# A change to a kernel

A Trainium2 kernel in raw Bass. Each change is traced through the code before it is run; then its result is given, and at the end why.

## The inputs

From the reference program:

~~~python
D_MODEL = 1024
BATCH = 1
SEQ = 256
DEPTH = 2
M_HEADS = 4
M_HEAD_DIM = 128
M_WIDTH = M_HEADS * M_HEAD_DIM
M_CHUNK = 128
CONV_WIDTH = 4
A_HEADS = 8
A_HEAD_DIM = 64
A_WIDTH = A_HEADS * A_HEAD_DIM
MOBA_BLOCK = 256
MOBA_TOPK = 3
Q_CHUNK = 16
REL_BUCKETS = 32
REL_MAX_DIST = 1024
D_FF_DENSE = 2816
N_EXPERTS = 8
TOP_K = 2
D_FF_EXPERT = 3584
N_DENSE = (DEPTH + 1) // 2
N_MOE = DEPTH // 2
EPS = 1e-6
IN_SIZES = (M_WIDTH, M_WIDTH, M_WIDTH, M_WIDTH, M_HEADS, M_HEADS, A_WIDTH, A_WIDTH, A_WIDTH, D_MODEL, D_MODEL)
IN_WIDTH = sum(IN_SIZES)
kernel_name = 'hybrid_mlstm_moba_moe_block'
_drawn_inputs = setup_inputs
def setup_inputs(seed: int = 0) -> dict:
    key = jax.random.key(seed)
    ks = jax.random.split(key, 24)
    f32 = jnp.float32
    def w(k, shape, fan_in):
        return jax.random.normal(k, shape, f32) * (fan_in ** -0.5)
    def gain(k, shape):
        return 1.0 + 0.05 * jax.random.normal(k, shape, f32)
    return {
        'x': jax.random.normal(ks[0], (BATCH, SEQ, D_MODEL), f32),
        'rel_bias': 0.1 * jax.random.normal(ks[1], (REL_BUCKETS, A_HEADS), f32),
        'mix_norm_g': gain(ks[2], (DEPTH, D_MODEL)),
        'w_in': w(ks[3], (DEPTH, D_MODEL, IN_WIDTH), D_MODEL),
        'conv_w': w(ks[4], (DEPTH, CONV_WIDTH, 2 * M_WIDTH), CONV_WIDTH),
        'conv_b': 0.02 * jax.random.normal(ks[5], (DEPTH, 2 * M_WIDTH), f32),
        'igate_b': 0.1 * jax.random.normal(ks[6], (DEPTH, M_HEADS), f32),
        'fgate_b': 3.0 + 3.0 * jax.random.uniform(ks[7], (DEPTH, M_HEADS), f32),
        'mlstm_norm_g': gain(ks[8], (DEPTH, M_WIDTH)),
        'q_norm_g': gain(ks[9], (DEPTH, A_HEAD_DIM)),
        'k_norm_g': gain(ks[10], (DEPTH, A_HEAD_DIM)),
        'w_branch_a': w(ks[11], (DEPTH, M_WIDTH, D_MODEL), M_WIDTH),
        'w_branch_b': w(ks[12], (DEPTH, A_WIDTH, D_MODEL), A_WIDTH),
        'w_out': w(ks[13], (DEPTH, D_MODEL, D_MODEL), D_MODEL),
        'ffn_norm_g': gain(ks[14], (DEPTH, D_MODEL)),
        'dense_w_gate': w(ks[15], (N_DENSE, D_MODEL, D_FF_DENSE), D_MODEL),
        'dense_w_up': w(ks[16], (N_DENSE, D_MODEL, D_FF_DENSE), D_MODEL),
        'dense_w_down': w(ks[17], (N_DENSE, D_FF_DENSE, D_MODEL), D_FF_DENSE),
        'router_w': w(ks[18], (N_MOE, D_MODEL, N_EXPERTS), D_MODEL),
        'expert_w_gate': w(ks[19], (N_MOE, N_EXPERTS, D_MODEL, D_FF_EXPERT), D_MODEL),
        'expert_w_up': w(ks[20], (N_MOE, N_EXPERTS, D_MODEL, D_FF_EXPERT), D_MODEL),
        'expert_w_down': w(ks[21], (N_MOE, N_EXPERTS, D_FF_EXPERT, D_MODEL), D_FF_EXPERT),
    }
def setup_inputs(seed=0):
    import zlib
    import numpy as np
    out = dict(_drawn_inputs(seed))
    spreads = {}
    factors = {'igate_b': 64.0, 'q_norm_g': 4.535, 'k_norm_g': 3.655}
    for name, (base, spread) in spreads.items():
        noise = np.random.default_rng([zlib.crc32(name.encode()), seed]).standard_normal(out[name].shape)
        drawn = base * np.exp(spread * noise) if base else spread * noise
        out[name] = jnp.asarray(drawn.astype(out[name].dtype))
    for name, factor in factors.items():
        out[name] = (out[name] * factor).astype(out[name].dtype)
    return out
~~~

## The kernel

This version passes the check below. Parts that the changes do not touch are left out, as marked.

~~~python
from contextlib import ExitStack
import concourse.bass as bass
from concourse import mybir
F32 = mybir.dt.float32
F32R = mybir.dt.float32r
I32 = mybir.dt.int32
ALU = mybir.AluOpType
ACT = mybir.ActivationFunctionType
AX = mybir.AxisListType.X
P = 128
D = 1024
KT = D // P
S = 256
A = S // P
NL = 2
MH, MD = 4, 128
# ... lines 17 to 20 left out
NE, FE = 8, 3584
EPS = 1e-6
NEG = -1e30
# ... lines 24 to 29 left out
COLS = 512
MIX = 60
FFD = FD // COLS * 12 + 6
FFE = FE // COLS * 12
# ... lines 34 to 38 left out
UNITS = FFE // 2
# ... lines 40 to 51 left out
NARROW = P // 2
# ... lines 53 to 60 left out
R_MIXG, R_FFNG, R_CONVW, R_CONVB, R_MNG, R_QG, R_KG = 0, 16, 32, 96, 112, 120, 122
NVEC = 124
BT = 384
# ... lines 64 to 67 left out
        for kind, cc in (("gate", c), ("up", c), ("down", c - 1)):
# ... lines 69 to 76 left out
ROW, ROWS = FE, 2 * KT
RUN_ROWS = RUN * UNIT // ROW
NARROW_STEPS = ROWS + 2 * (FE // COLS)
WIDE_ROWS = 7 * ROWS // 2
def job_items(narrow):
    order = [("up" if r % 2 else "gate", r // 2) if narrow else ("up" if r // KT else "gate", r % KT) for r in range(ROWS)]
    rows = [(unit, r // RUN_ROWS // 2, r // RUN_ROWS % 2, r % RUN_ROWS, r % RUN_ROWS * ROW, ROW)
            for r, unit in enumerate(order)]
    downs, slots = [], [0, 0]
    for part in ((0, 2), (2, 2), (4, 2), (6, 1), (7, 1), (8, 2), (10, 2), (12, 1), (13, 1)):
# ... lines 87 to 93 left out
    for kind in ("gate", "up"):
# ... lines 95 to 116 left out
def program(nc, x_in, rel_bias, mix_norm_g, w_in, conv_w, conv_b, igate_b, fgate_b, mlstm_norm_g,
            q_norm_g, k_norm_g, w_branch_a, w_branch_b, w_out, ffn_norm_g, dense_gate, dense_up, dense_down,
            router_w, expert_gate, expert_up, expert_down, consts, x_turned, gain_columns, bias_rows, out):
    with ExitStack() as ctx:
        def sb(name, shape, dt=F32):
            return ctx.enter_context(nc.sbuf_tensor(name, shape, dt))
        def sem(name):
            return ctx.enter_context(nc.semaphore(name))
# ... lines 125 to 166 left out
        def mb(name, shape, dt=F32):
            return mix.enter_context(nc.sbuf_tensor(name, shape, dt))
# ... lines 169 to 181 left out
        def fb(name, shape, dt=F32):
            return ffn.enter_context(nc.sbuf_tensor(name, shape, dt))
# ... lines 184 to 190 left out
        def eb(name, shape, dt=F32):
            return moe.enter_context(nc.sbuf_tensor(name, shape, dt))
# ... lines 193 to 201 left out
        y_lo = once_of.enter_context(nc.sbuf_tensor("y_lo", [P, COLS], F32R))
# ... lines 203 to 206 left out
        y_hi = eb("y_hi", [P, D], F32R)
# ... lines 208 to 213 left out
        spread = eb("spread", [P, 2, A, P], F32R)
# ... lines 215 to 251 left out
        pA = ctx.enter_context(nc.psum_tensor("pA", [P, 4, 512], F32))
        pB = ctx.enter_context(nc.psum_tensor("pB", [P, 4, 512], F32))
# ... lines 254 to 271 left out
        B0, B1, B2, B3 = [pA[:, i, :] for i in range(4)]
        B4, B5, B6, B7 = [pB[:, i, :] for i in range(4)]
        def sum_bank(a, half):
            return (B0, B4, B6, B7)[2 * half + a]
# ... lines 276 to 433 left out
        def _(sp):
# ... lines 435 to 494 left out
            def once_free(g, use):
                name, k, units = ONCE[g]
                if use:
                    sp.wait_ge(s["n_used"], units[0] + 1)
# ... lines 499 to 508 left out
            def part_free(j, at_pass, run, at, size):
                owner, before = (j, at_pass - 1) if at_pass else (j - 1, UNITS // RING - 1)
                places = range(at // UNIT, -(-(at + size) // UNIT))
                if owner == 0:
                    sp.wait_ge(s["n_used"], max(first_of_ring[len(ring_of_first) - RING + RUN * run + q] for q in places) + 1)
# ... lines 514 to 520 left out
                else:
# ... lines 522 to 525 left out
                    sp.wait_ge(s["n_used"], UNITS + NARROW_STEPS * (narrow_before(owner) - 1) + last + 1)
            def slot_free(u):
                if ring_of_first[u] < RING:
                    first_free(*RING_SLOTS[ring_of_first[u]])
                else:
                    sp.wait_ge(s["n_used"], first_of_ring[ring_of_first[u] - RING] + 1)
            first_order = first_units()
            def expert(e, j, part=None):
# ... lines 534 to 555 left out
                for u in part or range(UNITS):
                    src, k = first_source(*first_order[u])
                    if in_halves(u):
# ... lines 559 to 564 left out
                        continue
# ... lines 566 to 574 left out
            for layer in range(NL):
                for i, c0 in enumerate(CHUNK_COLS):
                    if layer == 0 and i == 0:
                        first_chunk()
                        residual_and_constants()
                        continue
# ... lines 581 to 595 left out
                    dense()
            expert(0, 0, FIRST_ISSUE)
            rounds = load_pair_count(sp)
            for j in range(1, NE):
                chosen_expert(j)
            with sp.If(rounds > PAIRS):
                for j in range(NE, JOBS):
# ... lines 603 to 608 stand in the diff
            sp.wait_ge(s["stored"], 64)
        @block.gpsimd
        def _(g):
            nc.gpsimd.memset(eps[:], EPS).then_inc(s["pads_ready"], 1)
            nc.gpsimd.memset(one[:], 1.0).then_inc(s["pads_ready"], 1)
            wif = [w_in[layer][:, G0:G0 + 8].rearrange("(k p) n -> p k n", p=P) for layer in range(NL)]
            g.wait_ge(s["first_landed"], 16)
# ... lines 616 to 629 left out
        slot_gate = small[:, 200:202]
        PAIR = P + NARROW
# ... lines 632 to 635 left out
        SS, RSTD, RMS, SS0 = sm(0, A), sm(2, A), sm(4, A), sm(6, A)
# ... lines 637 to 646 left out
        def _(pe):
            mm = nc.tensor.matmul
            def piece(m, work, j=0, between=None, block0=None):
# ... lines 650 to 654 left out
                for g, (o, (lh, ll), cols, first, swap) in enumerate(work):
                    if between and g == between[0]:
                        between[1]()
                    for n, (l, r) in enumerate(((lh, hi), (lh, lo), (ll, hi))):
                        r = r[:, cols[0]:cols[1]]
                        ins = mm(o, r if swap else l, l if swap else r, start=first and n == 0, stop=True,
                                 skip_group_check=True)
# ... lines 662 to 676 left out
            def turn(o, src, first=True):
                return mm(o, src, ident, is_transpose=True, start=first, stop=True, skip_group_check=True)
            pe.wait_ge(s["zeros_ready"], 1)
            def keep_warm(n):
                for i in range(n):
                    mm(B0, g_lo[:, 0, 0:P], g_lo[:, 0, 0:512], start=True, stop=True)
# ... lines 683 to 693 left out
            def narrow(q, wq):
                pe.wait_ge(s["wg_lo_done"], wq)
                for k in range(KT):
                    pe.wait_ge(s["hT_lo_done"], 4 * q + k // 2 + 1)
                    mm(B5[0:16, 0:S], wg[:, k, :], hT_hi[:, k, :], start=(k == 0), stop=True, skip_group_check=True)
                    ins = mm(B5[0:8, 0:S], wg_hi[:, k, :], hT_lo[:, k, :], start=False, stop=True,
                             skip_group_check=True)
                ins.then_inc(s["narrow_psum"], 1)
            def narrow_turns(wq):
                pe.wait_ge(s["narrow_rows"], wq)
                for a in range(A):
                    ins = mm(B5[:, S + 16 * a:S + 16 * a + 16], narrow_sb[:, P * a:P * (a + 1)], ident[0:16, 0:16],
                             is_transpose=True, start=(a == 0), stop=True, skip_group_check=True)
# ... lines 707 to 709 left out
            def mixer(layer):
# ... lines 711 to 744 left out
                pe.wait_ge(s["rstd_ready"], 2 * layer + 1)
# ... lines 746 to 752 left out
                mm(B5[:, 0:8], block_of(TRIU), LF, start=True, stop=True).then_inc(s["cum_psum"], 1)
# ... lines 754 to 762 left out
                mm(B7[:, 0:8], block_of(LAST), ST0, start=True, stop=True).then_inc(s["mulast_psum"], 1)
# ... lines 764 to 818 left out
                def logits(pair):
# ... lines 820 to 823 left out
                    for i in range(2):
                        lanes = slice(AD * i, AD * (i + 1))
                        mm(pB[:, i, 0:P], qaT[lanes, pair, 0:P], kaT[lanes, pair, 0:P], start=True, stop=True,
                           skip_group_check=True)
                    for i in range(2):
                        lanes = slice(AD * i, AD * (i + 1))
                        mm(pB[:, i, P:P + S], qaT[lanes, pair, P:S], kaT[lanes, pair, :], start=False, stop=True,
                           skip_group_check=True).then_inc(s["lg_psum"], 1)
# ... lines 832 to 839 left out
                def weigh(pair):
# ... lines 841 to 844 left out
                    for n, (a, lo, hi) in enumerate(((0, 0, S), (1, P, S))):
                        for i in range(2):
                            h = 2 * pair + i
                            ins = mm(B7[AD * i:AD * (i + 1), c0 + lo:c0 + hi], av[:, a, AD * h:AD * (h + 1)],
                                     PT[i][:, S * n:S * n + hi - lo], start=(pair % 2 == 0 and n == 0), stop=True,
                                     skip_group_check=True)
# ... lines 851 to 988 left out
            mm(B7[:, 8:24], block_of(ONES), sel[:, 0:1, :].broadcast_to([P, 2, NE]), start=False, stop=True,
               skip_group_check=True)
# ... lines 991 to 1016 left out
            def scatter_half(n, a, half, wide):
                pe.wait_ge(s["y_hi_done"], 2 * n + 2)
                pe.wait_ge(s["y_lo_done"], 2 * n + 2)
# ... lines 1020 to 1023 left out
                rows = slice(0, P) if wide else slice(NARROW * half, NARROW * (half + 1))
                mm(B2, spread[rows, 0, a, :], y_hi[rows, cols], start=True, stop=True, skip_group_check=True)
                mm(B2, spread[rows, 0, a, :], (wide_lo if wide else y_lo)[rows, cols], start=False, stop=True,
                   skip_group_check=True).then_inc(s["scatter_psum"], 1)
            def scatter_narrow(n, a, banks, kind=1, start=True):
                pe.wait_ge(s["y_hi_done"], 2 * n + 2)
                for part in range(2):
                    if part:
                        pe.wait_ge(s["y_lo_done"], 2 * n + 2)
                    for half in range(2):
                        rows = slice(NARROW * half, NARROW * (half + 1))
                        ins = mm(banks[half], spread[rows, kind, a, :], (y_lo if part else y_hi)[rows, 0:512],
                                 start=part == 0 and (start or half == 0), stop=True, skip_group_check=True)
                        if part:
                            ins.then_inc(s["scatter_psum"], 1)
            def job(j, w):
                pe.wait_ge(s["n_x_ready"], w + 5)
                pe.wait_ge(s["spread_ready"], j + 1)
                for t, (kind, k, c) in enumerate(pieces):
# ... lines 1043 to 1049 left out
                    if kind == "down" and c == 0:
                        pe.wait_ge(s["aT_lo_done"], T0 + NCX * w + k + 1)
                        if k == 0:
                            pe.wait_ge(s["y_hi_done"], 2 * j)
                            pe.wait_ge(s["y_lo_done"], 2 * j)
# ... lines 1055 to 1071 left out
                    if t == 3:
                        pe.wait_ge(s["y_lo_done"], 2 * j)
# ... lines 1074 to 1081 left out
            def narrow_job(i, j, behind, ahead, w=0):
# ... lines 1083 to 1086 left out
                def gate_or_up(kind, c, k, weights):
                    rows = n_gate(c) if kind == "gate" else n_up(c)
                    return mm(n_bank(c)[rows, :], x_narrow[:, k, :], weights, start=(k == 0), stop=True,
                              skip_group_check=True)
                def column(halves_, at):
                    return halves_[at // 2][:, COLS * (at % 2):COLS * (at % 2 + 1)]
                def gates_ups(name, i):
                    if name == "single":
# ... lines 1095 to 1098 left out
                        ins.then_inc(s["n_used"], 2)
                        return
                    chunks_, per = (FOUR, 1) if name == "four" else (TWO, 2)
                    for kind in ("gate", "up"):
                        halves_ = unit(kind, name, i)
                        for n in range(per):
                            for m, c in enumerate(chunks_):
                                ins = gate_or_up(kind, c, per * i + n, column(halves_, len(chunks_) * n + m))
                        ins.then_inc(s["n_used"], 1)
                def row(kind, k):
# ... lines 1109 to 1111 left out
                    for c in range(NCX):
                        if (kind, k, c) == ("gate", 0, SINGLE) and behind == "wide":
                            pe.wait_ge(s["y_hi_done"], 2 * j)
                            pe.wait_ge(s["y_lo_done"], 2 * j)
# ... lines 1116 to 1122 left out
                    ins.then_inc(s["n_used"], 1)
# ... lines 1124 to 1128 left out
                def down(c):
                    pe.wait_ge(s["n_turned"], TURNS * i + c // 2 + 1)
                    acts = act_narrow[:, c // 2 % 2, :, n_up(c)]
                    for n in range(2):
# ... lines 1133 to 1140 left out
                        for h in range(2):
                            for o in range(2):
                                ins = mm(B2[NARROW * o:NARROW * (o + 1), :], acts[:, 2 * n + h, :],
                                         halves_[h][:, COLS * o:COLS * (o + 1)], start=(c == 0 and n == 0 and h == 0),
                                         stop=True, skip_group_check=True)
                        ins.then_inc(s["n_used"], 1)
# ... lines 1147 to 1181 left out
                if ahead:
                    pe.wait_ge(s["n_turned"], TURNS * i + 3)
                    pe.wait_ge(s["spread_ready"], j + 1)
                    if ahead == "wide":
# ... lines 1186 to 1191 left out
                if not ahead:
                    pe.wait_ge(s["spread_ready"], j + 1)
                    for a in range(A):
                        mm(sum_bank(a, 1), ident, x[:, a, 512:], start=True, stop=True, skip_group_check=True)
                down(4)
                down(5)
                down(6)
# ... lines 1199 to 1206 stand in the diff
            narrow_job(0, 0, None, "narrow")
            narrow_job(1, 1, "narrow", "wide")
            rounds = load_pair_count(pe)
            job(2, 0)
            narrow_job(2, 3, "wide", "wide", 1)
            with pe.Fori(1, rounds) as i:
                job(2 * i + 2, i)
# ... lines 1214 to 1217 left out
        def _(eng):
# ... lines 1219 to 1226 left out
            def split_to(m_end, w=0, j=0):
                while nxt[0] < min(m_end, cap[0]):
# ... lines 1229 to 1233 left out
                    f(like_raw(m, halves_slot(m)[0]), raw_slot(m),
                      ACT.Copy).then_inc(s["w_hi_done"], 1)
# ... lines 1236 to 1239 left out
            def first_rms():
                for a in range(A):
                    eng.wait_ge(s["in_rows_of_x"], 16 * A)
                    link(f(junk_v[:, a, :], x[:, a, :], ACT.Square, accum_out=SS[:, a:a + 1]))
                    f(RMS[:, a:a + 1], SS[:, a:a + 1], ACT.Sqrt, scale=1.0 / D, bias=eps[:]).then_inc(s["rms_ready"], 1)
            def rms_block(a):
                eng.wait_ge(s["x_ready"], 8 + A + a + 1)
                link(f(junk_v[:, a, 512:], x[:, a, 512:], ACT.Square, accum_out=SS[:, a:a + 1]))
                f(RMS[:, a:a + 1], SS[:, a:a + 1], ACT.Sqrt, scale=1.0 / D,
                  bias=SS0[:, a:a + 1]).then_inc(s["rms_ready"], 1)
            def rms_half(q, half):
                for a in range(A):
                    eng.wait_ge(s["x_ready"], 4 * (q - 1) + 2 * half + a + 1)
                    cols = slice(512 * half, 512 * (half + 1))
                    link(f(junk_v[:, a, cols], x[:, a, cols], ACT.Square, accum_out=SS[:, a:a + 1]))
                    if half == 0:
                        ins = f(SS0[:, a:a + 1], SS[:, a:a + 1], ACT.Identity, scale=1.0 / D, bias=eps[:])
                        if a == A - 1:
                            link(ins)
                            f(RMS, SS0, ACT.Sqrt)
                    else:
                        f(RMS[:, a:a + 1], SS[:, a:a + 1], ACT.Sqrt, scale=1.0 / D,
                          bias=SS0[:, a:a + 1]).then_inc(s["rms_ready"], 1)
# ... lines 1263 to 1270 left out
            def part_hi(q, b, g_row):
# ... lines 1272 to 1276 left out
                for i in range(2):
                    k = 2 * b + i
                    ins = f(dst[:, k, :], turned(q, b, i), ACT.Copy, scale=gain(q, g_row + k))
                ins.then_inc(s["hT_hi_done"], 1)
            def first_hi():
                for k, (x_landed, landed, hT_done, w_done) in enumerate(
                        ((s["in_first"], s["in_first_k"], s["first_hi"], s["first_hi"]),
                         (s["in_second"], s["first_landed"], s["hT_hi_done"], s["w_hi_done"]))):
                    cols = slice(COLS * k, COLS * (k + 1))
                    eng.wait_ge(x_landed, 16)
                    f(hT_hi[:, k, :], turned(0, 0, k), ACT.Copy, scale=gain(0, k)).then_inc(hT_done, 1)
                    eng.wait_ge(landed, 16)
                    f(halves_slot(0)[0][:, cols], raw_slot(0)[:, cols], ACT.Copy).then_inc(w_done, 1)
                nxt[0] = 1
            def narrow_hi(n):
# ... lines 1292 to 1294 left out
                f(wg_hi, wg_raw[:], ACT.Copy).then_inc(s["wg_hi_done"], 1)
            def mixer(layer):
# ... lines 1297 to 1308 left out
                eng.wait_ge(s["rstd_ready"], 2 * layer + 1)
                for i in range(2):
                    split_to(m0 + 8 + i + AHEAD)
                    eng.wait_ge(s["conv_evac"], 2 * layer + i + 1)
                    for t in range(4 * i, 4 * i + 4):
                        f(qk[:, t, :], conv_in[:, t, 0:S], ACT.Identity, scale=col(R_CONVW + layer * TAPS * KT + t),
                          bias=col(R_CONVB + layer * KT + t)).then_inc(s["tap_ready"], 1)
                def scaled(dst, banks, func):
                    for a in range(A):
                        ins = f(dst[:, a], banks[:, a, :], func, scale=RSTD[:, a:a + 1])
# ... lines 1319 to 1337 left out
                for a in range(A):
                    eng.wait_ge(s["sT_psum"], A * layer + a + 1)
                    f(sT[:, a], bank_as(pB[:, a, :], MH, P), ACT.Copy).then_inc(s["sT_ready"], 1)
                after(m0 + 23)
                scaled(aqk[:, 1], pA[:, 2:4, :], ACT.Copy)
                eng.wait_ge(s["c_psum"], layer + 1)
                for i in range(2):
                    ins = f(caug[:, 2 * i:2 * i + 2, :], bank_as(pB[:, 2 + i, :], 2, MD + 1), ACT.Copy)
# ... lines 1346 to 1348 left out
                for h in range(MH):
                    o = pB[:, 2 + h // 2, (MD + 1) * (h % 2):(MD + 1) * (h % 2 + 1)]
                    ins = f(st_sb[:, h, :], o, ACT.Copy, scale=EARG[:, h:h + 1])
# ... lines 1352 to 1355 left out
                f(CRMS, CSS, ACT.Sqrt, scale=1.0 / MD, bias=eps[:]).then_inc(s["cell_rms"], 1)
                split_to(m0 + 27 + AHEAD)
                eng.wait_ge(s["qkn_ss"], layer + 1)
                f(QRMS, QSS, ACT.Sqrt, scale=1.0 / AD, bias=eps[:]).then_inc(s["qkn_rms"], 1)
                after(m0 + 27)
                scaled(av, pA[:, 0:2, :], ACT.Copy)
# ... lines 1362 to 1367 left out
                for b in range(2):
                    eng.wait_ge(s["haT_psum"], 2 * layer + b + 1)
                    for i in range(2):
                        h = 2 * b + i
                        ins = f(haT_hi[:, h, :], pB[:, 2 + b, S * i:S * (i + 1)], ACT.Copy,
                                scale=col(R_MNG + MH * layer + h))
# ... lines 1374 to 1376 left out
                for w, (dst, row) in enumerate(((qaT, R_QG), (kaT, R_KG))):
                    eng.wait_ge(s["qaT_psum"], 2 * layer + w + 1)
                    f(dst, pB[:, 2 * w:2 * w + 2, :].rearrange("p b (t c) -> p (b t) c", t=2), ACT.Copy,
                      scale=col(row + layer)).then_inc(s["qaT_ready"], 1)
                split_to(m0 + 35 + AHEAD)
                def heads_hi(b):
                    eng.wait_ge(s["o_psum"], AH // 2 * layer + 2 * b + 2)
                    f(obT_hi[:, 2 * b:2 * b + 2, :], bank_as(B7, 2, S), ACT.Copy).then_inc(s["obT_hi_done"], 1)
                for h in range(AH):
                    n = AH * layer + h
                    eng.wait_ge(s["L_ready"], n + 1)
                    for t, (c0, c1) in enumerate(((0, P), (P, P + S))):
# ... lines 1389 to 1391 left out
                    if h == 3:
                        gate(8, ACT.Copy)
# ... lines 1394 to 1397 left out
                    f(PT[h % 2], B6[:, 0:384], ACT.Copy).then_inc(s["PT_ready"], 1)
# ... lines 1399 to 1407 left out
                for b in range(4):
# ... lines 1409 to 1411 left out
                    f((hT_hi, gT_hi)[layer][:, 2 * b:2 * b + 2, :], bank_as(pA[:, b, :], 2, S), ACT.Copy).then_inc(s["yT_hi"], 1)
# ... lines 1413 to 1418 left out
            turned_in(eng, slice(0, S + KT), s["in_first"])
            turned_in(eng, x_cols(1), s["in_second"])
            eng.wait_ge(s["pads_ready"], 2)
            f(RMS[:, 0:1], one[:], ACT.Sqrt)
            mixer(0)
            ta, en = turns(dense_order), ends(dense_order)
            for t in range(FFD):
                for c, w in enumerate(DENSE_W):
                    if t == en["gate", c]:
# ... lines 1428 to 1430 left out
                        else:
                            eng.wait_ge(s["rstd_ready"], 2)
                        for a in range(A):
                            ins = f(sg[:, a, 0:w], pA[:, a, 0:w], ACT.Silu, scale=RSTD[:, a:a + 1])
                        ins.then_inc(s["silu_done"], 1)
                    if t == ta[c]:
                        after(DN0 + t)
                        for b in range(2):
                            eng.wait_ge(s["aT_psum"], 2 * c + b + 1)
                            k = w // COLS + 1
                            f(aT_hi[:, c % 2, k * b:k * (b + 1), :], bank_as(pA[:, 2 + b, :], k, S),
                              ACT.Copy).then_inc(s["aT_hi_done"], 1)
            after(DN0 + FFD - 4)
            rms_half(2, 0)
            end_parts(2, R_MIXG + KT, DN0 + FFD - 1)
            mixer(1)
            for a in range(A):
                eng.wait_ge(s["xb_psum"], a + 1)
                f(xT[:, a, 0:512], pA[:, 2 + a, :], ACT.Copy).then_inc(s["xb_act"], 1)
            split_to(EX0 + AHEAD - 1)
            for a, n in ((0, 512), (1, 256)):
                rms_block(a)
                eng.wait_ge(s["xb_psum"], A + a + 1)
                f(xT[:, a, 512:512 + n], pA[:, a, 0:n], ACT.Copy).then_inc(s["xb_act"], 1)
            eng.wait_ge(s["rstd_ready"], 4)
            for a in range(A):
                f(xn_v[:, a, :], x[:, a, :], ACT.Copy, scale=RSTD[:, a:a + 1]).then_inc(s["xn_ready"], 1)
            split_to(EX0 + AHEAD)
            eng.wait_ge(s["route_exp"], 1)
            f(REXP, REXP, ACT.Exp).then_inc(s["route_sel"], 1)
            NCX, D0 = len(EXPERT_W), len(DENSE_W)
            T0 = 2 * D0
            def gathered(j):
                for b in range(4):
                    eng.wait_ge(s["gather_psum"], 2 * j + b + 1)
                    for h in range(2):
                        k = 2 * b + h
                        ins = f(jT_hi[:, k, :], pB[:, b, PAIR * h:PAIR * h + P], ACT.Copy,
                                scale=col(R_FFNG + KT + k))
                    ins.then_inc(s["xg_hi_done"], 1)
            def output_rows(j):
                eng.wait_ge(s["scatter_psum"], 4 * j)
                eng.wait_ge(s["spread_ready"], j + 1)
                for half in range(2):
                    f(y_hi[:, 512 * half:512 * (half + 1)], pA[:, 2 + half, :], ACT.Copy, scale=slot_gate[:, 0:1])\
                        .then_inc(s["y_hi_done"], 1)
            def job(j, w):
                cap[0] = EX0 + FFE
                for t in range(FFE):
                    for c in range(NCX):
# ... lines 1481 to 1483 left out
                        if t == TURN_AT[c]:
                            after(EX0 + t, w, j)
                            eng.wait_ge(s["aT_psum"], T0 + NCX * w + c + 1)
                            f(ex_hi[:, c % 2], bank_as(turn_bank(c), 4, P), ACT.Copy).then_inc(s["aT_hi_done"], 1)
# ... lines 1488 to 1490 left out
            def narrow_job(i, j, behind, ahead, w=0):
                for c in range(NCX):
                    last = ("up", "four", KT - 1) if c in FOUR else ("up", "two", 3) if c in TWO else ("up", "single", 1)
                    if not behind:
                        eng.wait_ge(s["n_used"], first_at[last] + 1)
                    elif c != SINGLE:
                        eng.wait_ge(s["n_ups"], (NCX - 1) * w + c + 1)
                    else:
                        eng.wait_ge(s["n_used"], UNITS + NARROW_STEPS * w + ROWS)
# ... lines 1500 to 1503 left out
                if ahead == "wide":
                    gathered(j + 1)
                if ahead == "wide":
                    cap[0] = EX0 + AHEAD
                    split_to(EX0 + AHEAD, w, j + 1)
                eng.wait_ge(s["n_used"], UNITS + NARROW_STEPS * w + NARROW_STEPS if behind else UNITS)
                if behind:
# ... lines 1511 to 1521 stand in the diff
            job(2, 0)
            narrow_job(2, 3, "wide", "wide", 1)
            with eng.Fori(1, rounds) as i:
                job(2 * i + 2, i)
                narrow_job(i + 2, 2 * i + 3, "wide", "wide", i + 1)
            job(2 * rounds + 2, rounds)
            narrow_job(rounds + 2, 2 * rounds + 3, "wide", None, rounds + 1)
        @block.vector
        def _(eng):
            tt, ts, stt = nc.vector.tensor_tensor, nc.vector.tensor_scalar, nc.vector.scalar_tensor_tensor
# ... lines 1532 to 1548 left out
            def rstd(q):
                eng.wait_ge(s["rms_ready"], A * q + A)
                ins = nc.vector.reciprocal(RSTD, RMS)
                ins.then_inc(s["rstd_ready"], 1)
                eng.wait_ge(s["rstd_ready"], q + 1)
# ... lines 1554 to 1561 left out
            def first_lo():
                for k, (hT_in, w_in_, w_at, hT_done, w_done) in enumerate(
                        ((s["first_hi"], s["first_hi"], 2, s["first_lo"], s["first_lo"]),
                         (s["hT_hi_done"], s["w_hi_done"], 1, s["hT_lo_done"], s["w_lo_done"]))):
                    cols = slice(COLS * k, COLS * (k + 1))
# ... lines 1567 to 1589 left out
            def mixer(layer):
# ... lines 1591 to 1609 left out
                for a in range(A):
                    ins = stt(pre[:, a, :], pre[:, a, :], RSTD[:, a:a + 1], gbias[:, layer, :], ALU.mult, ALU.add)
# ... lines 1612 to 1615 left out
                ts(minf, fp, 0.0, None, ALU.min)
# ... lines 1617 to 1722 left out
                def scale_probs(h):
                    eng.wait_ge(s["P_ready"], AH * layer + h + 1)
                    link(nc.vector.reciprocal(SUMS[:, 2 * h:2 * h + 2], SUMS[:, 2 * h:2 * h + 2]))
                    for t, (c0, c1) in enumerate(((0, P), (P, P + S))):
                        ins = ts(L[h % 2][:, c0:c1], L[h % 2][:, c0:c1], SUMS[:, 2 * h + t:2 * h + t + 1], None, ALU.mult)
# ... lines 1728 to 1732 left out
                for h in range(AH):
# ... lines 1734 to 1747 left out
                    ts(MX[:, 2 * h:2 * h + 2], MX[:, 2 * h:2 * h + 2], -1.0, None, ALU.mult).then_inc(s["L_ready"], 1)
# ... lines 1749 to 1758 left out
                def part(t, a, half):
                    return t[:, a, 512 * half:512 * (half + 1)]
                for half in range(2):
                    after(m0 + 45 + 2 * half)
                    for a in range(A):
                        ins = tt(part(ga, a, half), halves(pA, half)[a], part(ga, a, half), ALU.mult)
# ... lines 1765 to 1767 left out
                for a in range(A):
                    link(tt(part(gb, a, 0), halves(pB, 0)[a], part(gb, a, 0), ALU.mult))
                    ins = tt(part(ga, a, 0), part(ga, a, 0), part(gb, a, 0), ALU.add)
                ins.then_inc(s["y_ready"], 1)
                for b in range(4):
                    if b == 2:
                        eng.wait_ge(s["w_used"], piece_count(m0 + 51, 0))
                        for a in range(A):
                            link(tt(part(gb, a, 1), halves(pB, 1)[a], part(gb, a, 1), ALU.mult))
                            ins = tt(part(ga, a, 1), part(ga, a, 1), part(gb, a, 1), ALU.add)
# ... lines 1778 to 1812 left out
            for t in range(FFD):
                for c, w in enumerate(DENSE_W):
                    if t == en["up", c]:
# ... lines 1816 to 1819 left out
                        for a in range(A):
                            ins = stt(act[:, a, 0:w], pA[:, 2 + a, 0:w], RSTD[:, a:a + 1], sg[:, a, 0:w], ALU.mult,
# ... lines 1822 to 1830 left out
                                .then_inc(s["aT_lo_done"], 1)
            for half in range(2):
                add_banks(2, half, DN0 + FFD - 4 + 3 * half)
                for b in (2 * half, 2 * half + 1):
                    part_lo(2, b, R_MIXG + KT)
            nc.vector.memset(v[:, :, :, MD:], 1.0)
            link(nc.vector.memset(conv_in[:, :, 0:TAPS - 1], 0.0))
            mixer(1)
            eng.wait_ge(s["xb_psum"], 2 * A)
            nc.vector.tensor_copy(xT[:, 1, 768:], B4[:, 0:256]).then_inc(s["xb_dve"], 1)
            eng.wait_ge(s["rms_ready"], 8)
            nc.vector.reciprocal(RSTD, RMS).then_inc(s["rstd_ready"], 1)
            for a in range(A):
                eng.wait_ge(s["narrow_psum"], NL + a + 1)
                nc.vector.tensor_copy(parts_sb[:, P * a:P * (a + 1)], (B6, B5)[a][:, 0:P]).then_inc(s["narrow_rows"], 1)
            lg = sm(8, 16).rearrange("p (a e) -> p a e", a=A)
            t1, hot1, hot2 = [sm(c, 16).rearrange("p (a e) -> p a e", a=A) for c in (24, 40, 56)]
            m1, m2, idx = sm(72, A), sm(74, A), sm(76, A)
            def wide(t):
                return t.unsqueeze(2).broadcast_to([P, A, NE])
            eng.wait_ge(s["logit_psum"], 1)
            link(nc.vector.tensor_copy(lg, bank_as(B7, A, NE)))
            others = lg.unsqueeze(2).broadcast_to([P, A, NE, NE])
            own = lg.unsqueeze(3).broadcast_to([P, A, NE, NE])
            link(tt(pairs[:, :, :, NE:], others, own, ALU.is_equal))
            tt(pairs[:, :, :, 0:NE], others, own, ALU.is_gt)
            link(tt(pairs[:, :, :, NE:], pairs[:, :, :, NE:], lower.unsqueeze(1).broadcast_to([P, A, NE, NE]), ALU.mult))
            link(nc.vector.tensor_reduce(t1, pairs, AX, ALU.add))
            sel = sel_v
            ts(sel, t1, 2.0, None, ALU.is_lt).then_inc(s["sel_ready"], 1)
            ts(hot1, t1, 0.0, None, ALU.is_equal)
            link(ts(hot2, t1, 1.0, None, ALU.is_equal))
# ... lines 1863 to 1867 left out
            eng.wait_ge(s["rstd_ready"], 4)
            tt(REXP, REXP, RSTD, ALU.mult).then_inc(s["route_exp"], 1)
            def gate_table():
                eng.wait_ge(s["route_sel"], 1)
                link(ts(m1, REXP, 1.0, None, ALU.add))
                link(nc.vector.reciprocal(m1, m1))
# ... lines 1874 to 1879 left out
            for a in range(A):
                ins = ts(pick[:, a, :], cst[:, IOTA_NARROW, :], t1[:, a, 0:1], -1.0, ALU.subtract, ALU.is_equal)
# ... lines 1882 to 1886 left out
            link(ts(keys[:, :, 0:NE], t1, -1.0, None, ALU.add))
            def rank_experts():
# ... lines 1889 to 1900 left out
                link(ts(narrow, ranks, WIDE_JOBS - 0.75, None, ALU.is_gt))
            def place_jobs():
                ts(far, narrow, float(NARROW), float(-P), ALU.mult, ALU.add)
                link(ts(places[:, 0:NE], ranks, 2.0, 2.0, ALU.mult, ALU.add))
                link(stt(places[:, 0:NE], narrow, float(-1 - 2 * WIDE_JOBS), places[:, 0:NE], ALU.mult, ALU.add))
                ts(places[:, NE:THIRD], places[:, 0:NE], float(NE), None, ALU.add)
# ... lines 1907 to 1911 left out
                link(ts(idx[:, 0:1], idx[:, 0:1], 0.5, float(MORE_PAIRS), ALU.is_gt, ALU.mult))
                ts(pair_count[:], idx[:, 0:1], float(PAIRS), None, ALU.add).then_inc(s["plan_ready"], 1)
            def fill_table():
# ... lines 1915 to 1917 left out
                for r in range(ROUNDS):
                    part = hits[:, :, NE * r:NE * (r + 1)]
                    ins = tt(part, part, cst[:, IOTA:IOTA + 1, 0:NE].broadcast_to([P, JOBS, NE]), ALU.mult)
# ... lines 1921 to 1926 left out
                ts(keys[:, :, THIRD:UNUSED], keys[:, :, NE:NE + 1], float(-P), None, ALU.add)
                ts(keys[:, :, UNUSED:], keys[:, :, NE:NE + 1], float(-2 * S), None, ALU.add)
                nc.vector.tensor_copy(gates[:, :, THIRD:], gates[:, :, 0:1].broadcast_to([P, A, JOBS - THIRD]))
                link(nc.vector.tensor_copy(gates[:, :, NE:THIRD], gates[:, :, 0:NE]))
            def choose(j, kind):
# ... lines 1932 to 1939 left out
                lk(ts(hj, places, jcount, None, ALU.is_equal))
                lk(ts(jcount, jcount, 1.0, None, ALU.add))
# ... lines 1942 to 1948 left out
                for a in range(A):
                    ts(places_of[:, a, :], numbers[:, 0:NARROW] if kind == "second" else numbers, cur[:, a, 0:1], None,
                       ALU.is_equal)
                    ins = ts(gates_of[:, a, :], numbers, cur[:, a, 0:1], cur[:, a, 1:2], ALU.is_equal, ALU.mult)
                ins.then_inc(s["pick_ready"], 1)
            def spread_out(n, kind, bank):
                eng.wait_ge(s["spread_psum"], n + 1)
                turned_gates = bank[:, 0:A * P]
                nc.vector.tensor_reduce(slot_gate[:, kind:kind + 1], turned_gates, AX, ALU.add)
                ts(spread[:, kind], bank_as(bank, A, P), 0.0, None, ALU.is_gt).then_inc(s["spread_ready"], 1)
            def output_lo(n, lo, bank, kind, halves_done):
                eng.wait_ge(s["y_hi_done"], 2 * n + halves_done)
                cols = slice(512 * (halves_done - 1), 512 * halves_done) if kind == "wide" else slice(0, 512)
                gate = slot_gate[:, 0:1] if kind in ("wide", "first") else slot_gate[:, 1:2]
                stt(lo, bank, gate, y_hi[:, cols].bitcast(F32), ALU.mult, ALU.subtract)\
                    .then_inc(s["y_lo_done"], 1 if kind == "wide" else 2)
            def choose_first():
                gate_table()
                for a in range(A):
                    ins = ts(gated[:, a, :], pick[:, a, :], gates[:, a, 0:1], None, ALU.mult)
# ... lines 1969 to 1971 left out
            def gathered(w, j):
# ... lines 1973 to 1980 left out
                rows = pB[:, :, 0:2 * PAIR].rearrange("p b (h t) -> p b h t", h=2)[:, :, :, P:]
                gain = vec[:, R_FFNG + KT:R_FFNG + 2 * KT].rearrange("p (b h) -> p b h", h=2).unsqueeze(3)\
                    .broadcast_to([P, 4, 2, NARROW])
                tt(x_narrow[:].rearrange("p (b h) t -> p b h t", h=2), rows, gain, ALU.mult).then_inc(s["n_x_ready"], 1)
            def add_half(n, a, half, bank):
                eng.wait_ge(s["scatter_psum"], 4 * n + 2 * a + half + 1)
                y = x[:, a, 512 * half:512 * (half + 1)]
                tt(y, bank, y, ALU.add).then_inc(s["added"], 1)
            def job(j, w):
                cap[0] = EX0 + FFE
                for t in range(FFE):
# ... lines 1992 to 2002 left out
                    if t in (0, 31):
                        split_to(EX0 + (t + 6 if t == 0 else t + 3), w)
                        for half in range(2):
                            add_half(j - 1, t // 31, half, (B2, B0)[half])
# ... lines 2007 to 2013 left out
            def gathered_narrow(j, parts):
                for half in range(2):
                    eng.wait_ge(s["gather_psum"], 2 * j + half + 1)
                    k0 = KT // 2 * half
                    gain = vec[:, R_FFNG + KT + k0:R_FFNG + KT + k0 + KT // 2].unsqueeze(2)\
                        .broadcast_to([P, KT // 2, NARROW])
                    tt(x_narrow[:, k0:k0 + KT // 2], bank_as(parts[half], KT // 2, NARROW), gain, ALU.mult)\
                        .then_inc(s["n_x_ready"], 1)
            def narrow_job(i, j, behind, ahead, w=0):
# ... lines 2023 to 2025 left out
                def product(c):
                    rows = n_up(c)
                    eng.wait_ge(s["n_silu_done"], NCX * i + c + 1)
                    acts = grouped(ex_act[rows, c // 2 % 2])
                    tt(acts, spaced(n_bank(c)[rows, :]), acts, ALU.mult).then_inc(s["n_act_done"], 1)
# ... lines 2031 to 2035 left out
                else:
                    for a in range(A):
                        for half in range(2):
                            add_half(j - 1, a, half, B2)
                if ahead:
                    choose(j + 1, ahead)
                if ahead == "wide":
# ... lines 2043 to 2062 left out
                if ahead == "wide":
                    gathered(w, j + 2)
                    spread_out(j + 1, 0, B0)
                if ahead == "narrow":
                    spread_out(j + 1, 1, B7)
                turned(3)
                if ahead == "narrow":
                    eng.wait_ge(s["n_used"], UNITS)
                    gathered_narrow(j + 1, (B6, B3))
# ... lines 2072 to 2077 stand in the diff
                        eng.wait_ge(s["scatter_psum"], 4 * j + 2 * a + 1)
                        eng.wait_ge(s["added"], 4 * j)
                        y = x[:, a, 0:512]
                        tt(y, sum_bank(a, 0), y, ALU.add).then_inc(s["last_added"], 1)
            gathered_narrow(0, (B6, B3))
            choose_first()
            narrow_job(0, 0, None, "narrow")
# ... lines 2085 to 2093 left out
def tables():
# ... lines 2095 to 2104 left out
    c[:, IOTA_NARROW] = r % NARROW
    return c.reshape(P, 8 * P)
def bias_table(rel_bias):
# ... lines 2108 to 2113 left out
    rows = np.where(np.arange(BT) < S, rel_bias[bucket].T, np.float32(NEG))
    return np.ascontiguousarray(rows[:, ::-1].astype(np.float32))
def gain_table(arrays):
    import numpy as np
    rows = [arrays[n].reshape(-1, P) for n in ("mix_norm_g", "ffn_norm_g", "conv_w", "conv_b", "mlstm_norm_g")]
    rows += [np.tile(arrays[n], (1, 2)) for n in ("q_norm_g", "k_norm_g")]
    return np.ascontiguousarray(np.concatenate(rows).T)
# ... lines 2121 to 2141 left out
~~~

## The check

Each version is built for the chip and then run in the instruction-level simulator with its race detector on. The run must end, and the outputs must be finite and agree with the reference within bounds. A version can fail by a data race, a semaphore race, a deadlock, NaN or inf, wrong values, a read of memory that it has not written, or a refusal by the build. The simulator fills memory that was never written with NaN and refuses most reads of bytes that still belong to an earlier tile.

## Change 1, to the kernel above

~~~diff
--- before.py
+++ after.py
@@ -603,6 +603,8 @@
                     chosen_expert(j)
             for a in range(A):
                 for half in range(2):
+                    if (a, half) == (A - 1, 1):
+                        continue
                     sp.wait_ge(s["summed" if half else "last_added"], a + 1)
                     cols = slice(512 * half, 512 * (half + 1))
                     sp.dma_start(out[0, P * a:P * (a + 1), cols], x[:, a, cols]).then_inc(s["stored"], 16)
@@ -1199,8 +1201,17 @@
                 if ahead == "narrow":
                     gather_narrow(j + 1, (B6, B3))
                 if not ahead:
-                    for a in range(A):
-                        scatter_narrow(j, a, (sum_bank(a, 0), sum_bank(a, 1)), start=False)
+                    pe.wait_ge(s["y_hi_done"], 2 * j + 2)
+                    for part, y in enumerate((y_hi, y_lo)):
+                        if part:
+                            pe.wait_ge(s["y_lo_done"], 2 * j + 2)
+                        for a in range(A):
+                            for half in range(2):
+                                rows = slice(NARROW * half, NARROW * (half + 1))
+                                ins = mm(sum_bank(a, half), spread[rows, 1, a, :], y[rows, 0:512], start=False,
+                                         stop=True, skip_group_check=True)
+                                if part:
+                                    ins.then_inc(s["scatter_psum"], 1)
             keep_busy(1)
             pe.wait_ge(s["xn_ready"], 2)
             gather_narrow(0, (B6, B3))
@@ -1511,11 +1522,17 @@
                     eng.wait_ge(s["scatter_psum"], 4 * j)
                 kind = 1 if behind else 0
                 eng.wait_ge(s["spread_ready"], j + 1)
-                f(y_hi[:, 0:512], B2, ACT.Copy, scale=slot_gate[:, kind:kind + 1]).then_inc(s["y_hi_done"], 2)
+                if ahead:
+                    f(y_hi[:, 0:512], B2, ACT.Copy, scale=slot_gate[:, kind:kind + 1]).then_inc(s["y_hi_done"], 2)
+                else:
+                    f(y_hi[:, 0:256], B2[:, 0:256], ACT.Copy, scale=slot_gate[:, kind:kind + 1])\
+                        .then_inc(s["y_hi_done"], 1)
                 if not ahead:
                     for a in range(A):
                         eng.wait_ge(s["scatter_psum"], 4 * j + 2 * a + 2)
                         f(x[:, a, 512:], sum_bank(a, 1), ACT.Copy).then_inc(s["summed"], 1)
+                    eng.wait_ge(s["summed"], A)
+                    eng.dma_start(out[0, P * (A - 1):P * A, 512:], x[:, A - 1, 512:]).then_inc(s["stored"], 16)
             narrow_job(0, 0, None, "narrow")
             narrow_job(1, 1, "narrow", "wide", 0)
             rounds = load_pair_count(eng)
@@ -2072,6 +2089,10 @@
                 if ahead == "wide":
                     cap[0] = EX0 + AHEAD
                     split_to(EX0 + AHEAD, w)
+                if not ahead:
+                    eng.wait_ge(s["n_used"], UNITS + NARROW_STEPS * w + NARROW_STEPS)
+                    eng.wait_ge(s["scatter_psum"], 4 * j)
+                    ts(y_hi[:, 256:512], B2[:, 256:512], slot_gate[:, 1:2], None, ALU.mult).then_inc(s["y_hi_done"], 1)
                 output_lo(j, y_lo[:], B2, "narrow" if behind else "first", 2)
                 if not ahead:
                     for a in range(A):
~~~

### Trace

1. The hunks, in order.
 - SP: the output loop skips `(A - 1, 1)`, so three stores remain there. It touches `stored`, `summed`, `last_added`, `out`.
 - PE: in the `not ahead` tail, `scatter_narrow(..., start=False)` becomes an open loop with `part` outermost. It touches banks `sum_bank(a, half)` = B0, B4, B6, B7, reads `spread`, `y_hi`, `y_lo`, and increments `scatter_psum`.
 - ScalarE: in the last job it writes only `y_hi[:, 0:256]` and adds 1 instead of 2 to `y_hi_done`. It then issues one output DMA.
 - VectorE: in the last job it waits on `n_used` and `scatter_psum`, writes `y_hi[:, 256:512]` from `B2[:, 256:512]`, and adds 1 to `y_hi_done`.

2. Does the store count still close? SP issues (0,0), (0,1), (1,0): 3 × 16 = 48. ScalarE adds 16, which makes 64, and `sp.wait_ge(s["stored"], 64)` needs all four. The Trainium skill's DMA page warns that intermediate values on a shared semaphore say nothing about which transfer landed. The only printed wait is on the full total, so that warning does not apply. The four destinations are disjoint quarters of `out`.

3. Does the new DMA read finished bytes? Its source `x[:, 1, 512:]` is written by the second `f(x[:, a, 512:], ...)`, whose completion raises `summed` to 2. `eng.wait_ge(s["summed"], A)` with A = 2 stands before the DMA. HWDGE from ScalarE is a plain fp32 copy over 128 partitions, and no other printed line writes those columns afterwards. This one closes.

4. Do the two increments of `y_hi_done` confuse a wait? Earlier jobs bring it to 2j. VectorE waits for `scatter_psum` ≥ 4j before its increment, and the scatter of job j-1 itself needed `y_hi_done` at 2j. Thus VectorE cannot feed an earlier wait. From 2j, one step comes from ScalarE and one from VectorE. The waits for this job, PE's `2 * j + 2` and `output_lo` with `halves_done` 2, need both. No printed wait in this job asks for 2j+1. The value sum agrees.

5. Can VectorE's new waits deadlock? `n_used` reaches `UNITS + NARROW_STEPS * w + NARROW_STEPS` from PE's `down` steps, the same value that ScalarE awaits. PE's downs need the activation turns, and `turned(3)` precedes the new wait on VectorE. `scatter_psum` 4j belongs to the previous wide job, whose additions stand earlier on VectorE through `add_half(j - 1, a, half, B2)`. `slot_gate[:, 1:2]` was written on VectorE in `choose`/`spread_out`; the exact call for the last job is left out. ScalarE uses the same column, because `kind` is 1 with `behind` set. No cycle appears.

6. Is `output_lo` correctly fed? It waits for 2j+2, so both halves of `y_hi[:, 0:512]` have landed, including VectorE's own half through its semaphore. The result is `y_lo = B2 * gate - y_hi` over 512 columns. The `ts` operands are legal: one PSUM input, a `[P, 1]` scalar, an fp32r SBUF output, and 256 columns on each side.

7. ScalarE reads `B2[:, 0:256]` and VectorE reads `B2[:, 256:512]`: does anything order them? Both are released by the same `n_used` and `scatter_psum` values, and no wait stands between the two reads. The columns are disjoint, but the bank and all four quadrants are the same. The Trainium skill's PSUM page says that such a ScalarE-read with VectorE-read pairing collides even on disjoint columns. This is a real hazard on silicon. It is read against read with no shared byte, so whether the race detector reports it is not settled by the printed lines. The question stays open.

8. The PE counts: part 1 increments in the order (0,0), (0,1), (1,0), (1,1), giving 4j+1 to 4j+4. VectorE waits for 4j+1 and 4j+3 for half 0. ScalarE waits for 4j+2 and 4j+4 for half 1. These agree, and matmuls complete in program order.

9. The start flags: are they the same as before? The old helper has `start=part == 0 and (start or half == 0)`. Called with `start=False`, it gives for a = 0:
 - part 0, half 0: True;
 - part 0, half 1: False;
 - part 1: False for both.
 For a = 1 the result is the same. B0 and B4 were therefore opened afresh, while B6 and B7 were continued. The new loop passes `start=False` for every one of the eight matmuls, so B0 and B4 lose their opening matmul.

10. Is something else opening B0 and B4? The printed preparation is `mm(sum_bank(a, 1), ident, x[:, a, 512:], start=True, ...)`, which fills only half 1: B6 and B7. It puts x into them, and ScalarE then copies the total into x. For half 0, VectorE executes `tt(y, sum_bank(a, 0), y, ALU.add)`, adding x itself, so those banks must hold the scatter alone. No hunk clears them, and the old flags never needed them clear.

11. What do B0 and B4 hold at that point? The narrow job spreads seven chunks of gate and up over `n_bank(c)`, with B2 as the down accumulator; the mapping is left out. Earlier printed uses of these banks are matmuls too: B4 in `xT[:, 1, 768:]`, B0 in the add of the wide job and in `spread_out(j + 1, 0, B0)`. By the PSUM page, a write without `first_mm` adds where the bit is set and overwrites only where it is clear, and reads by other engines change no bits. Columns written by the last PE user have their bits set.

12. The effect by hand: (a=0, half=0) computes B0 = old B0 + spread · y_hi, then + spread · y_lo. VectorE adds that to `x[:, 0, 0:512]`. B4 does likewise for `x[:, 1, 0:512]`. The left-over gate, up or turned values are finite and generally of order one, so `out[:, 0:512]` would be off for many tokens. A bank whose bits were all cleared without rewriting would escape; a matmul that clears bits also sets those of the columns it writes.

13. Weighing. Missing opens of B0 and B4 corrupt the first output half on every schedule, with finite numbers and no hang. The shared reads of B2 are a second hazard, dependent on timing and on what the detector counts as a conflict; if it is reported, it would come first. Waits, store count and semaphore sums hold. The forecast is wrong values, with a bank conflict as the alternative.

Verdict before the run: it gives wrong values (chance of passing: 4 in 100).

### Result

The version failed with a data race.

~~~text
PsumBankConflict: PSUM bank conflict (core 0): Activation READ(pA) and the earlier DVE READ(pA) both use PSUM bank 2, partitions 0-31, and nothing orders them: the earlier instruction is DVE instruction #1140 and engine Activation is only synchronized with DVE instructions through #1139.
Prior Instruction I-15161 : DVE TensorScalarPtr wait:S[scatter_psum]>=R[DVE_tmp_15158] out=[dt.float32r@y_hi_set+256:[[1024, 128], [1, 256]]] in=[dt.float32@pA_set+1280:[[2048, 128], [1, 256]], dt.float32@small_set+201:[[256, 128], [1, 1]]] op0=AluOpType.mult reverse0=False op1=AluOpType.bypass reverse1=False apply_transpose=False is_tensor_scalar_addr=False is_scalar_tensor_tensor=False is_tensor_tensor_scan=False negate_second_output=False  update:S[y_hi_done]++1
Current Instruction I-12335 : ACT Activation wait:S[spread_ready]>=R[Activation_tmp_12332] out=[dt.float32r@y_hi_set:[[1024, 128], [1, 256]]] in=[dt.float32@pA_set+1024:[[2048, 128], [1, 256]], 0, dt.float32@small_set+201:[[256, 128], [1, 1]], 0] func=ActivationFunctionType.Copy  update:S[y_hi_done]++1
~~~

## Trying a fix

Step 7 found it: Activation I-12335 and DVE I-15161 (#1140) read B2, bank 2 of pA, while Activation is synchronized only through #1139. The DVE read needs a wait for Activation's `y_hi_done` increment. Step 9's lost opening of B0 and B4 is mended too.

~~~diff
--- before.py
+++ after.py
@@ -1209,5 +1209,6 @@
                             for half in range(2):
                                 rows = slice(NARROW * half, NARROW * (half + 1))
-                                ins = mm(sum_bank(a, half), spread[rows, 1, a, :], y[rows, 0:512], start=False,
+                                ins = mm(sum_bank(a, half), spread[rows, 1, a, :], y[rows, 0:512],
+                                         start=not part and not half,
                                          stop=True, skip_group_check=True)
                                 if part:
@@ -2093,4 +2094,5 @@
                     eng.wait_ge(s["n_used"], UNITS + NARROW_STEPS * w + NARROW_STEPS)
                     eng.wait_ge(s["scatter_psum"], 4 * j)
+                    eng.wait_ge(s["y_hi_done"], 2 * j + 1)
                     ts(y_hi[:, 256:512], B2[:, 256:512], slot_gate[:, 1:2], None, ALU.mult).then_inc(s["y_hi_done"], 1)
                 output_lo(j, y_lo[:], B2, "narrow" if behind else "first", 2)
~~~

From 2j, only ScalarE can supply 2j+1, since VectorE's increment follows its wait; the two B2 reads are therefore ordered, and `output_lo` still waits for 2j+2. ScalarE awaits nothing behind that wait, so no cycle appears. Restored starts clear B0 and B4 once each and keep x in B6 and B7. The remaining risk is a conflict that the first error hid, perhaps around the ScalarE store or the earlier B4 opening; it looks small. Chance of passing: 87 in 100.

The patched version passed the check.

The run confirms that the patched version passes; it was not run on a chip. The added wait cures the conflict with no surplus order and keeps the two-engine split, but gives up the overlap of the B2 reads. "ScalarE awaits nothing behind that wait" is false: it later awaits `scatter_psum`, which needs VectorE's increment; only its own `y_hi_done` increment comes free of it. No run tested the `start` hunk alone.

## Why change 1 failed

By the Trainium skill's PSUM page, two engines on one bank and quadrant need an order, reads included; overlapping, this pairing measured `PSUM_COLLISION`, status 1004, with mostly wrong data. Before the change ScalarE alone copied B2, and `output_lo` waited for its count. On the second fault, the same page says a matmul without `first_mm` adds wherever bits are set; the old helper opened B0 and B4. This kernel was not run on a chip.

The trace in hindsight. Step 7 traced the exact pair, then left it open because the reads share no byte. The page it cited keeps engines apart by bank × quadrant, reads alike, and the check runs a race detector. The check does not name bank conflicts, but an unordered pair that breaks the page's rule was the stronger ground for a forecast; the result files it as a data race.

Step 13 called this hazard dependent on timing and forecast wrong values, with the bank conflict only as the alternative. The message objects to missing order, not to overlap. Step 13 was right that it would come first: the scatter matmuls start only after `pe.wait_ge(s["y_hi_done"], 2 * j + 2)`, which needs both reads of B2 finished.

The second fault, in steps 9 to 12, is real in the flags. The patched version restores the openings with `start=not part and not half`. The wrong values were not run; "on every schedule" in step 13 is stronger than the printed lines allow, since the earlier bank contents were not traced to their last writer.

Step 5 also credits `choose` with writing `slot_gate`; the printed writer is `spread_out`.

To carry over. When two engines access one PSUM bank in the same 32-partition quadrant, look for a wait that orders the accesses, also where both only read. Disjoint columns do not separate them, and waiting on the same producer counts does not order them; different quadrants or different banks need no such wait.
